# A change to a kernel

A Trainium2 kernel in raw Bass. Each change is traced through the code before it is run; then its result is given, and at the end why.

## The inputs

From the reference program:

~~~python
D_MODEL = 1024
BATCH = 1
SEQ = 256
DEPTH = 2
LRU_WIDTH = D_MODEL // 2
LRU_BLOCKS = 8
LRU_BLOCK = LRU_WIDTH // LRU_BLOCKS
CONV_WIDTH = 4
LRU_C = 8.0
RET_HEADS = 8
RET_DIM = 64
RET_WIDTH = RET_HEADS * RET_DIM
RET_CHUNK = 128
RET_THETA = 10000.0
AB_IN = 2 * LRU_WIDTH + 4 * RET_WIDTH
AB_OUT = LRU_WIDTH + RET_WIDTH
NSA_HEADS = 16
NSA_KV_GROUPS = 4
NSA_HEAD_DIM = 64
NSA_REP = NSA_HEADS // NSA_KV_GROUPS
KV_WIDTH = NSA_KV_GROUPS * NSA_HEAD_DIM
CMP_LEN = 32
CMP_STRIDE = 16
SLC_LEN = 64
SLC_TOPK = 16
WINDOW = 512
NSA_QBLOCK = 32
ROPE_THETA = 500000.0
ROT_DIM = NSA_HEAD_DIM // 4
NSA_IN = NSA_HEADS * NSA_HEAD_DIM + 6 * KV_WIDTH + 3 * NSA_HEADS
FFN_HIDDEN = ((8 * D_MODEL // 3 + 255) // 256) * 256
EPS = 1e-6
NEG = -1e30
BIG = 1e30
N_EVEN = (DEPTH + 1) // 2
N_ODD = DEPTH // 2
GRID_W = 64
CTX_LEN = 256
HEAD_DIM = 64
BRANCH_W = 256
N_BRANCH = 4
A_Q_HEADS = 4
A_KV_HEADS = 2
D_Q_HEADS = 4
D_KV_HEADS = 2
FNET_GROUPS = 4
SGU_GROUPS = 4
GROUP_W = 64
def setup_inputs(seed=0):
    out = dict(first_inputs(seed))
    for name, value in second_inputs(seed + 1).items():
        if name != "x":
            out[name + "_2"] = value
    return out
def setup_inputs(seed=0):
    import zlib
    import numpy as np
    out = dict(_drawn_inputs(seed))
    spreads = {}
    factors = {'attn_norm': 4.966,
     'conv_b': 2.922,
     'gate_a_b': 8.0,
     'gate_x_b': 8.0,
     'cmp_pe_k': 8.0,
     'cmp_pe_v': 32.118,
     'ffn_norm': 5.9,
     'final_norm': 5.69,
     'ctx_2': 4.615,
     'norm_w_2': 8.0,
     'b_ada_2': 3.622,
     'qn_a_2': 8.0,
     'kn_a_2': 8.0,
     'qn_d_2': 8.0,
     'kn_d_2': 8.0,
     'sink_d_2': 8.0,
     'b_sp_2': 8.0,
     'b_merge_2': 8.0}
    for name, (base, spread) in spreads.items():
        noise = np.random.default_rng([zlib.crc32(name.encode()), seed]).standard_normal(out[name].shape)
        drawn = base * np.exp(spread * noise) if base else spread * noise
        out[name] = jnp.asarray(drawn.astype(out[name].dtype))
    for name, factor in factors.items():
        out[name] = (out[name] * factor).astype(out[name].dtype)
    return out
~~~

## The kernel

This version passes the check below. Parts that the changes do not touch are left out, as marked.

~~~python
import numpy as np
import concourse.bass as bass
from concourse import mybir
from contextlib import ExitStack
import itertools
F32 = mybir.dt.float32
F32R = mybir.dt.float32r
BF16 = mybir.dt.bfloat16
ALU = mybir.AluOpType
ACT = mybir.ActivationFunctionType
# ... lines 11 to 17 stand in the diff
HI, LO = 48, 112
SWAPPED = ("hq", "hk", "nks", "nkw", "nq0", "nq1", "nq2", "nq3", "k0", "k1")
# ... lines 20 to 22 left out
class Signal:
    def __init__(self, sem):
        self.sem, self.n, self.value = sem, 0, {}
    def tick(self, name=None):
        self.n += 1
        if name is not None:
            self.value[name] = self.n
        return self.sem, 1
    def mark(self, name):
        self.value[name] = self.n
    def now(self):
        return self.sem, self.n
    def of(self, name):
        return self.sem, self.value[name]
class Counting(Signal):
    def of(self, name):
        return self.sem, self.value.get(name, 1)
class Banks:
# ... lines 41 to 44 left out
        self.next, self.holds, self.turns = 0, [None] * 8, {}
    def take(self, name, n=1, among=None):
# ... lines 47 to 52 left out
        gone = {}
# ... lines 54 to 62 left out
    def emptied(self, name, signal):
        self.empty.setdefault(name, {})[signal.sem] = signal.n
# ... lines 65 to 84 left out
def build(nc, A, out):
    ctx = ExitStack()
    with ctx:
        def sb(name, cols, dt=F32):
            return ctx.enter_context(nc.sbuf_tensor(name, [128, cols], dt))
        def sem(name):
            return ctx.enter_context(nc.semaphore(name))
        PL, PN = _params_layout()
        CL, CN = _consts_layout()
# ... lines 94 to 98 left out
        ring = sb("ring", NSLOT * SLOT)
        par = sb("par", PN)
        con = sb("con", CN)
        sb("before_x", 88)
        X = sb("X", 4096)[:, :].rearrange("p (k n) -> p k n", k=8)
# ... lines 104 to 108 left out
        XH, XL = XX[:, 0], XX[:, 1]
# ... lines 110 to 112 left out
        MOD = sb("MOD", 100)
# ... lines 114 to 124 left out
        s_pe, s_ve, s_ac, s_gp = sem("tensor_did"), sem("vector_did"), sem("scalar_did"), sem("gpsimd_did")
        s_stage = [sem(f"stage_landed{j}") for j in range(NSTAGE)]
        s_hi, s_lo = sem("weight_high"), sem("weight_low")
        s_slot = [sem(f"ring_landed{i}") for i in range(NSLOT)]
        s_const = [sem(f"const_landed{i}") for i in range(6)]
        s_x = [sem(f"x_landed{i}") for i in range(4)]
        s_quarter = [sem(f"quarter_landed{i}") for i in range(4)]
# ... lines 132 to 137 stand in the diff
            return par[:, a:a + n]
        def C(name, i=0, n=None):
            a, m = CL[name]
            return con[:, a + i:a + (m if n is None else i + n)]
        def view(at, cols, shape=None, **dims):
            v = arena[:, at:at + cols]
            return v.rearrange(shape, **dims) if shape else v
        four, two = dict(shape="p (a n) -> p a n", a=4), dict(shape="p (a n) -> p a n", a=2)
        eight = dict(shape="p (a n) -> p a n", a=8)
        ident = C("ident")
        SQ0, SQ1 = view(0, 2048, **eight), view(2048, 2048, **eight)
        SQC = C("decay").rearrange("p (k n) -> p k n", k=8)
        RT = SM[:, 256:512]
        MODS = [MOD[:, 48 * l:48 * l + 48].rearrange("p (m v) -> p m v", v=2) for l in range(2)]
        first, cut = CL["bones2"][0] + 2, CL["decay"][0]
        NOW, CTX = slice(0, 256), slice(256, 512)
# ... lines 154 to 175 left out
        def quarter(j):
            src, raw, hi, lo, _ = half(j // 2)
            return [v[:, j % 2 * 512:j % 2 * 512 + 512] for v in (src, raw, hi, lo)]
        def load(e, m):
            src, raw, _, _, j = half(m)
# ... lines 181 to 185 left out
            e.dma_start(raw, src).then_inc(s_stage[j], 16)
        def high(e, m):
# ... lines 188 to 191 left out
            e.activation(hi, raw, ACT.Copy).then_inc(s_hi, 1)
# ... lines 193 to 205 left out
        class Chunk:
# ... lines 207 to 211 left out
            def arrive(self, e, k):
                m = 2 * self.n + 1 + (k >= self.blocks // 2)
                if m > self.come:
                    self.come = m
                    if m > 2:
# ... lines 217 to 223 stand in the diff
        def ring_load(e, rings, name, src):
            n, i, cols = rings.n, rings.n % NSLOT, src.shape[-1]
            rings.n += 1
            if n >= NSLOT:
                e.wait_ge(*(ve if n - NSLOT in ROWS else pe).of(f"ring{n - NSLOT}"))
            e.dma_start(ring[:, i * SLOT:i * SLOT + cols], src).then_inc(s_slot[i], 16)
        def ring_take(e, rings, cols, shape, **dims):
            while rings.n in ROWS:
                rings.n += 1
            n, i = rings.n, rings.n % NSLOT
            rings.n += 1
            e.wait_ge(s_slot[i], 16 * (n // NSLOT + 1))
            return ring[:, i * SLOT:i * SLOT + cols].rearrange(shape, **dims), n
        def tile(e, name, n=1, among=None):
            ap, gone = banks.take(name, n, among)
            for s, v in gone:
                e.wait_ge(s, v)
            return ap
        def product(e, dst, w, k, cols, xh, xl, start, stop, turned=False):
# ... lines 243 to 251 left out
        def features(e, dst, w, c, name, x=None, xs=NOW, parts=(XH, XL)):
            for k in range(8):
                if x:
                    x(k)
                last = product(e, dst, w, k, slice(c, c + 128), parts[0][:, k, xs], parts[1][:, k, xs], k == 0, k == 7)
            last.then_inc(*pe.tick(name))
        def rows(e, dst, w, t, cols, name, x=None, base=0, parts=(XH, XL)):
            xs = slice(base + t * 128, base + t * 128 + 128)
            for k in range(8):
                if x:
                    x(k)
                last = product(e, dst, w, k, cols, parts[0][:, k, xs], parts[1][:, k, xs], k == 0, k == 7, turned=True)
# ... lines 264 to 330 left out
        def adapted_vector(e, p, src, gain, shift, inv, t, xs, hold=None):
# ... lines 332 to 351 left out
        def run(*work):
            work = list(work)
            while work:
                work = [g for g in work if next(g, g) is not g]
        def meet(e, *names):
            for s, n in zip((pe, ve, ac, gp), names * 4):
                e.wait_ge(*s.of(n))
# ... lines 359 to 390 left out
        def parts_scalar(e, p, src, ready, ks=range(8)):
# ... lines 392 to 458 left out
        def hybrid_tensor(e, flow, rings):
# ... lines 460 to 531 left out
            rms = rms_tensor(e, "hn", H.cat, lambda k: (e.wait_ge(s_const[2], 16), e.wait_ge(*ac.of(f"hn.sq{k}"))))
# ... lines 533 to 694 left out
            e.tensor_tensor(H.cos, C("rcos"), RT, ALU.mult).then_inc(*ve.tick())
# ... lines 696 to 763 left out
        def hybrid_scalar(e, flow):
# ... lines 765 to 807 left out
            for t in range(4):
                e.wait_ge(*ve.of(f"h.xr{t // 2}"))
                e.activation(H.conv[:, t, :], H.xr[:, t, 0:256], ACT.Identity, scale=P("conv_w", t * 4),
                             bias=P("conv_b", t)).then_inc(*ac.tick(f"h.tap{t}"))
# ... lines 812 to 823 left out
            for j in range(2):
                for g, dst, bias in ((0, H.gr, "ga_b"), (1, H.gi, "gx_b")):
                    e.wait_ge(*pe.of(f"h.gate{g}{j}"))
                    for h in range(2):
                        e.activation(dst[:, 2 * j + h, :], banks[f"h.gate{g}{j}"][:, h * 256:(h + 1) * 256], ACT.Sigmoid,
                                     bias=P(bias, 2 * j + h)).then_inc(*ac.tick(f"h.gate{g}{j}"))
# ... lines 830 to 878 left out
        def hybrid_sync(e, flow, rings):
            xT = A["xT"].rearrange("p (k n) -> p k n", k=8)
            ms = list(flow.ahead())
            for j in range(4):
                e.dma_start(X[:, 2 * j:2 * j + 2, NOW], xT[:, 2 * j:2 * j + 2, :]).then_inc(s_x[j], 16)
                src, raw, _, _ = quarter(j)
# ... lines 885 to 898 left out
        def ffn_tensor(e, flow, l, beside):
            p = f"f{l}"
            rms = rms_tensor(e, p, SQ0, lambda k: e.wait_ge(*ac.of(f"{p}.sq{k}")))
# ... lines 902 to 928 left out
        def ffn_vector(e, flow, l, q, beside):
# ... lines 930 to 962 left out
            rows = iter([(t, v) for t in range(9, 14) for v in range(2)] if l == 0 else [])
# ... lines 964 to 966 left out
            for m in range(8):
# ... lines 968 to 974 left out
                e.tensor_tensor(X[:, m, NOW], banks[f"{p}.w2.{m}"][:, 0:256], X[:, m, NOW], ALU.add).then_inc(
# ... lines 976 to 982 left out
        def ffn_scalar(e, flow, l, q, beside):
            p = f"f{l}"
            def high(c):
                e.wait_ge(*ve.of(f"{p}.hh.{c}"))
                for k in (2 * c, 2 * c + 1):
                    e.activation(hidden(k)[:, 0, :], F.hh[c % 3][:, k % 2, :], ACT.Copy).then_inc(*ac.tick(f"{p}.yh{k}"))
            for c in range(11):
# ... lines 990 to 992 left out
                high_next(e, flow)
                if c == 0:
# ... lines 995 to 1013 stand in the diff
                    if m + j == 0:
                        high(10)
# ... lines 1016 to 1019 left out
                else:
# ... lines 1021 to 1023 left out
                    e.activation(SQ1[:, m, :], X[:, m, NOW], ACT.Square, scale=P("final_norm", m)).then_inc(
                        *ac.tick(f"n00.sq{m}"))
                next(beside, None)
            ac.mark(f"{p}.end")
# ... lines 1028 to 1037 stand in the diff
                e.tensor_tensor(F.sg[c % 3], F.sg[c % 3], spread(RT, 2, 256), ALU.mult).then_inc(*gp.tick(f"{p}.gate{c}"))
            for m in range(8):
                next(beside, None)
            gp.mark(f"{p}.end")
# ... lines 1042 to 1048 stand in the diff
                    e.dma_start(X[:, :, CTX], A["ctxT"].rearrange("p (k n) -> p k n", k=8)).then_inc(s_const[5], 16)
        class Unit:
# ... lines 1051 to 1077 left out
        def evenly(N, steps):
            return [-(-(n + 1) * steps // (N + 3)) + -n * steps // (N + 3) for n in range(N + 3)]
        def attend_tensor(e, p, units, S, T, scores, values, beside, steps, last=None, behind=iter(())):
            N, NT = len(units), len(T)
            def turn(n):
                u, s = units[n], probs(S, n, units[n])
                b = tile(e, f"{p}.turn{n}", 2 if u.nj * u.heads > 4 else 1, (4,))
                e.wait_ge(*ve.of(f"{p}.scaled{n}"))
                if u.packed:
                    t = e.transpose(b[0:u.kp, 0:128], s.rearrange("p q h j -> p (q h j)"), ident)
                for jt in range(0 if u.packed else u.nj):
                    for i in range(u.heads):
                        c = (jt * u.heads + i) * 128
                        t = e.transpose(b[0:u.kp, c:c + 128], s[:, i // u.hh, i % u.hh, jt * 128:jt * 128 + u.kp], ident)
                t.then_inc(*pe.tick(f"{p}.turn{n}"))
            scores(0)
            for n in range(N + 3):
                if n + 1 < N:
                    scores(n + 1)
                if n >= 3:
                    values(n - 3, T[(n - 3) % NT])
                for _ in range(steps[n]):
                    next(beside, None)
                if N - 1 <= n <= N and last:
                    last(n - N + 1)
                if 1 <= n <= N:
                    turn(n - 1)
                for _ in range(steps[n]):
                    next(behind, None)
            if last:
                last(2)
            run(beside)
            run(behind)
        def attend_vector(e, p, units, S, T, finish, beside, steps, share):
# ... lines 1112 to 1158 left out
        def turned(e, signal, p, n, u, T, a, z):
# ... lines 1160 to 1162 left out
            dst, src = T[n % len(T)][0:u.kp, a:z], banks[f"{p}.turn{n}"][0:u.kp, a:z]
            if signal is ve:
                e.tensor_copy(dst, src).then_inc(*ve.tick(f"{p}.turned{n}"))
                banks.emptied(f"{p}.turn{n}", ve)
            else:
                e.activation(dst, src, ACT.Copy).then_inc(*ac.tick(f"{p}.turned{n}"))
                banks.emptied(f"{p}.turn{n}", ac)
        def attend_scalar(e, p, units, S, T, beside, steps, share, done=lambda n: None):
            N = len(units)
            def exps(n):
                u, s, v = units[n], probs(S, n, units[n]), scored(p, n, units[n])
                nm, sm, se = [small(n, i, u) for i in range(3)]
                e.wait_ge(*ve.of(f"{p}.max{n}"))
                if n >= 3:
                    e.wait_ge(*pe.of(f"{p}.turn{n - 3}"))
                for q in range(2):
                    for h in range(u.hh):
                        rate = u.rate if isinstance(u.rate, float) else u.rate[:, q, h:h + 1]
                        e.activation(s[:, q, h, :], v[:, q, h, :], ACT.Exp, bias=nm[:, q, h:h + 1], scale=rate,
                                     accum_out=sm[:, q, h:h + 1]).then_inc(*ac.tick(f"{p}.exp{n}"))
                banks.emptied(f"{p}.score{n}", ac)
                if u.sink is not None:
                    e.activation(se, se, ACT.Exp).then_inc(*ac.tick(f"{p}.exp{n}"))
            for n in range(N + 3):
                if n < N:
                    exps(n)
                if n < N:
                    for _ in range(steps[n]):
                        next(beside, None)
                if n >= 3:
                    done(n - 3)
                if 1 <= n <= N:
                    u = units[n - 1]
                    turned(e, ac, p, n - 1, u, T, 0, min(u.turned, 512) if share else u.turned)
                if n >= N:
                    for _ in range(steps[n]):
# ... lines 1199 to 1212 stand in the diff
            if v == 0:
                e.wait_ge(*ac.of(f"m.rows{l}"))
# ... lines 1215 to 1217 left out
            e.scalar_tensor_tensor(out=(M.spent, w)[v], in0=w, scalar=1.0, in1=M.rows[:, v, :], op0=ALU.mult, op1=ALU.mult,
                                   accum_out=MODS[0][:, t, v:v + 1]).then_inc(*ve.tick(f"m.row{t}"))
            if v == 1 and t % 2 == 1:
# ... lines 1221 to 1285 stand in the diff
        N.bufk, N.bufv = [view(5120 + 960 * n, 960, "p (l n) -> p l n", l=16) for n in range(2)]
        N.vs, N.vw = [view(7040 + 512 * n, 512, "p (t c) -> p t c", t=2) for n in range(2)]
        N.ks, N.kw = [view(8064 + 512 * n, 512, **two) for n in range(2)]
        N.gk = view(10112, 60)
        N.kcT, N.kct = [view(10232 + 32 * n, 32, **two) for n in range(2)]
        N.gvp = view(13298, 656)
        N.vcs = view(10322, 512, "p (i d) -> p i d", i=8)
        N.Tc = view(10834, 128)
        N.gt = view(11090, 96, "p (t c) -> p t c", t=2)
        N.pe2 = view(11186, 64)
        N.S = [view(11250 + 1024 * n, 1024) for n in range(3)]
        N.w2 = view(14340, 128, "p (a c) -> p a c", a=2)
# ... lines 1298 to 1305 stand in the diff
        def nsa_value(n):
            it, t2, f, _ = N.at[n]
            return banks[f"n.value{it}{t2}{f}"][:, 0:256].rearrange("p (h n) -> p h n", h=2)
        N.part, N.value = nsa_part, nsa_value
# ... lines 1310 to 1321 left out
        def nsa_tensor(e, flow, rings):
            rms = rms_tensor(e, "nn", SQ0, lambda k: e.wait_ge(*ac.of(f"nn.sq{k}")))
# ... lines 1324 to 1376 left out
                at = 80 * i - 16 * (i % 4)
                t = e.matmul(b[0:64, i * 64:i * 64 + 64], N.gvp[:, at:at + 64], w2[:, 1, :], start=True, stop=True)
# ... lines 1379 to 1388 stand in the diff
                    e.wait_ge(*ve.of("nkc.roped"))
                    e.wait_ge(*gp.of("nkw.roped"))
# ... lines 1391 to 1394 left out
                scores_tensor(e, "n", n, N.units[n], lambda h: N.q[:, t2 * 4 + 2 * f + h, it * 128:it * 128 + 128],
                              (N.kcT, N.ks, N.kw)[br][:, t2, 0:N.units[n].J])
            held = {}
            def values(n, T):
# ... lines 1399 to 1420 left out
            def begin(j, ks):
# ... lines 1422 to 1424 left out
                for k in ks:
                    e.wait_ge(*ve.of(f"n.x{N.last[k // 2]}"))
                    t = product(e, held["b"][:, j * 512:j * 512 + 256], w, k, slice(j * 128, j * 128 + 128), XH[:, k, NOW],
                                XL[:, k, NOW], k == 0, k == 7)
                return t
# ... lines 1430 to 1436 stand in the diff
            held["out"].done()
            residual_tensor(e, flow, "n", "nsa_out", None, 1)
            pe.mark("n.end")
        def nsa_vector(e, flow):
            def blocks():
                e.wait_ge(s_pe2, 48)
                for src, dst, what in ((N.kc, N.bufk, 0), (N.vc, N.bufv, 1)):
                    for g in range(4):
                        r = slice((g % 2) * 64, (g % 2) * 64 + 64)
                        for a in range(2):
                            for lh in range(2):
# ... lines 1448 to 1451 left out
                                e.tensor_tensor(dst[a * 64:a * 64 + 64, lh * 8:lh * 8 + 8, g * 15:g * 15 + 15], sv[:, a],
                                                pv.to_broadcast([64, 8, 15]), ALU.add).then_inc(*ve.tick("n.blocks"))
                                yield
            rms, work = rms_vector(e, "nn"), blocks()
# ... lines 1456 to 1501 left out
            e.wait_ge(*gp.of("n.zero"))
# ... lines 1503 to 1509 left out
            kc = N.kcT[:, :, 0:15]
            e.tensor_tensor(kc, kc, spread(C("ecos"), 2, 15), ALU.mult).then_inc(*ve.tick())
# ... lines 1512 to 1529 stand in the diff
                    e.wait_ge(*ac.of(f"n.xh{n}"))
# ... lines 1531 to 1537 stand in the diff
            e.wait_ge(*pe.of("f0.end"))
            e.dma_start(N.pe2[0:64, :], A["pe"]).then_inc(s_pe2, 16)
            e.dma_start(N.pe2[64:128, :], A["pe"]).then_inc(s_pe2, 16)
            e.dma_start(view(14340, 128), A["cmp_w2"]).then_inc(s_pe2, 16)
# ... lines 1542 to 1567 left out
            e.wait_ge(*gp.of("n.zero"))
# ... lines 1569 to 1572 left out
            sums = banks["n.cv"][0:64, 0:60].rearrange("p (g a n) -> p g a n", g=4, a=1).to_broadcast([64, 4, 2, 15])
            e.activation(N.gvp[0:64, 0:640].rearrange("p (g a c) -> p g a c", g=4, a=2)[:, :, :, 0:15], sums,
                         ACT.Gelu_apprx_tanh).then_inc(*ac.tick("n.cv"))
# ... lines 1576 to 1591 stand in the diff
            rms_gpsimd(e, "nn")
            for v in (N.vcs, N.Tc, N.gk, N.gvp, N.kcT):
                e.wait_ge(*gp.now())
                e.memset(v, 0.0).then_inc(*gp.tick("n.zero"))
# ... lines 1596 to 1600 left out
            gp.mark("n.end")
        def nsa_ahead(e, rings):
# ... lines 1603 to 1611 stand in the diff
                yield
# ... lines 1613 to 1620 stand in the diff
            return lambda k: MODS[l][:, 8 + k, v:v + 1]
        def shift2(l, v):
            return lambda k: MODS[l][:, k, v:v + 1]
        SHIFT = MODS[1][:, 0:8, 0:1].to_broadcast([128, 8, 2])
        def context_tensor(e):
            rms = rms_tensor(e, "n01", SQC, lambda k: e.wait_ge(*ac.of(f"n01.sq{k}")))
# ... lines 1627 to 1630 left out
        def context_vector(e):
# ... lines 1632 to 1639 left out
            work = adapted_vector(e, "n01", X[:, :, CTX], gain2(0, 1), shift2(0, 1), banks["n01.inv"][:, 0:256], SQC, CTX,
# ... lines 1641 to 1644 left out
        def context_scalar(e):
# ... lines 1646 to 1651 left out
            e.wait_ge(*pe.of("f1.up"))
            work = adapted_scalar(e, "n01", shift2(0, 1), SQC, CTX)
# ... lines 1654 to 1689 left out
        def final_vector(e, flow):
            e.tensor_tensor(B.gain, MODS[0][:, 8:16, 0], P("final_norm", 0, 8), ALU.mult).then_inc(*ve.tick("fn.gain"))
# ... lines 1692 to 1696 left out
            e.tensor_scalar(B.m[:, 0:2], b[:, 0:2], EPS, None, ALU.add).then_inc(*ve.tick())
# ... lines 1698 to 1703 left out
            e.tensor_scalar(B.m[:, 2:4], B.u, EPS, None, ALU.add).then_inc(*ve.tick("fn.mean"))
# ... lines 1705 to 1716 left out
            for k in range(8):
                e.scalar_tensor_tensor(out=X[:, k, NOW], in0=X[:, k, NOW], scalar=P("final_norm", k),
                                       in1=banks["fn.inv1"][:, 0:256], op0=ALU.mult, op1=ALU.mult).then_inc(*ve.tick("fn.x"))
            banks.emptied("fn.inv1", ve)
        def final_scalar(e, flow):
            e.wait_ge(*pe.of("fn.sums1"))
# ... lines 1723 to 1729 stand in the diff
            e.tensor_tensor(B.r, B.m, C("mhalf", 0, 4), ALU.pow).then_inc(*gp.tick("fn.pow"))
        WS, WQ = SM[:, 520:524], SM[:, 524:528]
        def late_vector(e, L, br):
# ... lines 1733 to 1741 left out
            e.tensor_scalar(WQ[:, 2 * br:2 * br + 2], WS[:, 2 * br:2 * br + 2], P("qkn", L.l * 4 + br * 2), None,
                            ALU.mult).then_inc(*ve.tick(f"{p}.late"))
        def late_scalar(e, L, br):
            p = f"k{L.l}{br}"
            e.wait_ge(*ve.of(f"{p}.late"))
            for a in range(2):
                q = L.R[br][:, a, 0:256]
                e.activation(L.S3[br][:, a, 0:256], q, ACT.Square, bias=WS[:, 2 * br + a:2 * br + a + 1]).then_inc(
                    *ac.tick(f"{p}.sq"))
                e.wait_ge(*ac.now())
                e.activation(q, q, ACT.Identity, scale=P("qkn", L.l * 4 + br * 2),
                             bias=WQ[:, 2 * br + a:2 * br + a + 1]).then_inc(*ac.tick(f"{p}.raw"))
        def adapted(v):
            return f"n1{v}", shift2(1, v), ((SQ0, view(12288, 2048, **eight))[v], (NOW, CTX)[v])
        def between_vector(e, flow, L):
# ... lines 1757 to 1769 left out
            work = adapted_vector(e, p, X[:, :, CTX], gain2(1, 1), shift, banks["n11.inv"][:, 0:256], t, xs, "n11.inv")
# ... lines 1771 to 1774 left out
        def between_scalar(e, flow, L):
# ... lines 1776 to 1786 left out
            work = adapted_scalar(e, p, shift, t, xs)
# ... lines 1788 to 1840 left out
        MERGED = (0, 3, 2, 1)
# ... lines 1842 to 1861 left out
        def early_tensor(e, flow, L):
            norms = [rms_tensor(e, f"n1{v}", SQM[v], lambda k, v=v: e.wait_ge(*ac.of(f"n1{v}.sq{k}"))) for v in range(2)]
            steps = {(0, 1, 0): norms, (0, 1, 4): norms, (1, 0, 1): norms[:1], (1, 1, 4): norms[1:]}
# ... lines 1865 to 2083 left out
        def outer_tensor(e, flow, L, c, r, beside=None):
# ... lines 2085 to 2320 left out
        def gate_scalar(e, L, n):
# ... lines 2322 to 2326 left out
            e.activation(L.SG[n % 2], banks[f"g{l}.{m}.{i}"][:, 0:L.NT], ACT.Sigmoid,
                         bias=P("b_merge", l * 32 + MERGED[i] * 8 + m)).then_inc(*ac.tick(f"g{l}.{m}.{i}"))
# ... lines 2329 to 2372 left out
        def layer_tensor(e, flow, rings, L):
# ... lines 2374 to 2376 left out
            def scores(n):
# ... lines 2378 to 2383 left out
            def values(n, T):
# ... lines 2385 to 2437 left out
        def layer_vector(e, flow, L):
            l, NT = L.l, L.NT
            e.tensor_scalar(L.nsink, P("sink", l * 4, 4), -1.0, None, ALU.mult).then_inc(*ve.tick())
# ... lines 2441 to 2443 left out
            def finish(n):
# ... lines 2445 to 2455 left out
            for c in range(4):
                for i in range(4):
# ... lines 2458 to 2461 left out
                    for m in (2 * c, 2 * c + 1):
# ... lines 2463 to 2465 left out
                        if i == 0:
                            e.tensor_tensor(L.M[:, m, :], y, s, ALU.mult).then_inc(*ve.tick(f"y{l}.{m}.{i}"))
# ... lines 2468 to 2471 left out
                                e.wait_ge(*gp.of(f"u{l}.{n - 4}"))
                            e.tensor_tensor(u, y, s, ALU.mult).then_inc(*ve.tick(f"y{l}.{m}.{i}"))
# ... lines 2474 to 2479 stand in the diff
                e.tensor_tensor(EX[:, 1, :, 256:258], SHIFT, EX[:, 0, :, 256:258].bitcast(F32), ALU.subtract).then_inc(*ve.tick())
            for c in range(4):
                low_next(e, flow)
                for j in range(2):
                    m = 2 * c + j
                    e.wait_ge(*pe.of(f"o{l}.{m}"))
                    for v in range(NT // 256):
                        xs = slice(v * 256, v * 256 + 256)
                        e.scalar_tensor_tensor(out=X[:, m, xs], in0=banks[f"o{l}.{m}"][:, xs],
                                               scalar=MODS[l][:, 16 + m, v:v + 1], in1=X[:, m, xs], op0=ALU.mult,
                                               op1=ALU.add).then_inc(*ve.tick(f"o{l}.{m}.{v}"))
# ... lines 2491 to 2497 left out
        def layer_scalar(e, flow, L):
# ... lines 2499 to 2506 left out
            for c in range(4):
                for i in range(4):
# ... lines 2509 to 2512 left out
                    for m in (2 * c, 2 * c + 1):
                        if n > 1:
                            gate_scalar(e, L, n)
                        if i == 3:
                            e.wait_ge(*gp.of(f"u{l}.{n}"))
                            e.activation(L.MH[:, m, :], L.M[:, m, :], ACT.Copy).then_inc(*ac.tick(f"M{l}.xh{m}"))
# ... lines 2519 to 2524 stand in the diff
                if l == 0:
                    for m in (2 * c, 2 * c + 1):
                        e.wait_ge(*ve.of(f"o{l}.{m}.0"))
                        e.activation(EX[:, 0, m, 0:256], X[:, m, NOW], ACT.Copy, scale=gain2(1, 0)(m)).then_inc(
# ... lines 2529 to 2534 left out
        def layer_gpsimd(e, L):
# ... lines 2536 to 2546 left out
            for c in range(4):
                for i in range(4):
                    for m in (2 * c, 2 * c + 1):
                        if i > 0:
                            e.wait_ge(*ve.of(f"y{l}.{m}.{i}"))
                            e.wait_ge(*gp.now())
                            e.tensor_tensor(L.M[:, m, :], L.M[:, m, :], L.T2[n % 2], ALU.add).then_inc(*gp.tick(f"u{l}.{n}"))
                        if i == 3 and m % 2 == 0:
# ... lines 2555 to 2560 stand in the diff
            if l == 1:
                e.wait_ge(*pe.of("early"))
            ring_load(e, rings, f"sp_{l}", A[f"sp_{l}"])
# ... lines 2564 to 2571 stand in the diff
            hybrid_tensor(e, flow, rings)
            ffn_tensor(e, flow, 0, iter(()))
# ... lines 2574 to 2620 left out
        banks = Banks(psum)
        pe, ve, ac, gp = [Counting(s) for s in (s_pe, s_ve, s_ac, s_gp)]
# ... lines 2623 to 2625 left out
        pe, ve, ac, gp = [Signal(s) for s in (s_pe, s_ve, s_ac, s_gp)]
        for signal, before in zip((pe, ve, ac, gp), counted):
# ... lines 2628 to 2651 left out
def constants():
    CL, CN = _consts_layout()
# ... lines 2654 to 2697 left out
    end = np.arange(15) * 16 + 31
    vis = end[None, None, :] <= (np.arange(2)[:, None, None] * 128 + i[None, :, None])
    before = np.where(i[None, :] >= i[:, None], 0.0, NEG)
# ... lines 2701 to 2720 left out
def kernel(**inputs):
    import concourse.bacc as _bacc
    from concourse.bass_utils import run_bass_kernel_spmd as _run
    I = {k: np.asarray(v) for k, v in inputs.items()}
    def cols(w, c=256):
        K, N = w.shape
# ... lines 2727 to 2739 left out
    arr = {"xT": tokens(I["x"][0]), "ctxT": tokens(I["ctx_2"][0]), "consts": constants()}
# ... lines 2741 to 2753 left out
    put("b_ada", tiles(I["b_ada_2"]))
    put("norm_w2", tiles(I["norm_w_2"]))
# ... lines 2756 to 2778 left out
    arr["nsa_in"] = cols(w[:, order.ravel()])
    g = np.zeros((1, 128, 8, 256), np.float32)
    g[0, :, :, 0:48] = w[:, 2560:].reshape(8, 128, 48).transpose(1, 0, 2)
    arr["nsa_gates"] = g.reshape(1, 128, 2048)
    arr["nsa_out"] = cols(I["nsa_w_out"][0][qcols])
    arr["pe"] = np.ascontiguousarray(np.concatenate([I["cmp_pe_k"][0].T, I["cmp_pe_v"][0].T], 1))
    arr["cmp_1"] = np.concatenate([I[f"cmp_{n}_w1"][0].reshape(16, 128, 64).transpose(1, 0, 2).reshape(128, 1024)
                                   for n in "kv"], 1)
    arr["cmp_w2"] = np.zeros((128, 128), np.float32)
# ... lines 2788 to 2795 stand in the diff
        w = I["w_in_2"][l]
        order = np.arange(2816)
# ... lines 2798 to 2800 left out
        for h in list(range(0, 8)) + list(range(12, 16)):
            order[h * 64:h * 64 + 64] = order[h * 64:h * 64 + 64][partners(32)]
        arr[f"in_{l}"] = cols(w[:, order])
        arr[f"out_{l}"] = cols(I["w_out_2"][l])
# ... lines 2805 to 2824 left out
    arr = {k: np.ascontiguousarray(v) for k, v in arr.items()}
    A = {k: nc.dram_tensor(k, v.shape, mybir.dt.from_np(v.dtype), kind="ExternalInput").ap() for k, v in arr.items()}
# ... lines 2827 to 2831 left out
~~~

## The check

Each version is built for the chip and then run in the instruction-level simulator with its race detector on. The run must end, and the outputs must be finite and agree with the reference within bounds. A version can fail by a data race, a semaphore race, a deadlock, NaN or inf, wrong values, a read of memory that it has not written, or a refusal by the build. The simulator fills memory that was never written with NaN and refuses most reads of bytes that still belong to an earlier tile. The race detector takes semaphore waits and drains, with what follows from them, as order. Queue order serves between TensorE's matmuls and transposes, except in the row-tile case below; on another engine it does not order a compute instruction's write after an earlier compute instruction's read, whatever the distance. It also counts as data races, when nothing orders them, two engines on one PSUM bank and 32-partition quadrant, reads included; two matmuls from different row tiles of one tiling mode into one bank and quadrant; and two Pool instructions in which different Q7 cores both read or both write the same 16 partitions, the cores being counted from each operand's start partition. A wait on an engine's compute instruction covers its earlier compute instructions. Most reads of SBUF or PSUM bytes last written under another tensor's name are refused, padding included.

## Change 1, to the kernel above

~~~diff
--- before.py
+++ after.py
@@ -11,7 +11,7 @@
 AX = mybir.AxisListType
 EPS = 1e-6
 NSLOT = 3
-FNET = 28, 31
+FNET = 16, 19
 SLOT = 2048
 NSTAGE = 4
 ARENA = 18608
@@ -132,6 +132,7 @@
         s_pe2 = sem("pe_landed")
         s_out = sem("out_landed")
         s_rows = sem("vector_rows_landed")
+        s_tile = [sem(f"late_tile_landed{i}") for i in range(2)]
         s_swap = {name: sem(f"swapped_{name}") for name in SWAPPED}
         def P(name, i=0, n=1):
             a = PL[name][0] + i
@@ -217,7 +218,7 @@
                         e.wait_ge(s_lo, m - 2)
             def done(self):
                 pe.mark(f"chunk{self.n}")
-        ROWS = list(range(1, 8)) + list(range(21, 26))
+        ROWS = list(range(1, 8)) + list(range(9, 14))
         class Ring:
             def __init__(self):
                 self.n, self.names = 0, []
@@ -995,19 +996,16 @@
                     inverse_scalar(e, p)
                     if l == 0:
                         meet(e, *["h.end"] * 4)
-                        rows_load(e)
+                        rows_load(e, M.rows)
                     else:
-                        rows_silu(e, l)
+                        rows_silu(e, l, M.rows)
                 e.wait_ge(*ve.of(f"{p}.up.{c}"))
                 e.activation(F.sg[c % 3], F.sg[c % 3], ACT.Silu).then_inc(*ac.tick(f"{p}.silu{c}"))
                 if l + c == 0:
-                    rows_silu(e, l)
+                    rows_silu(e, l, M.rows)
                 if l + c == 0:
                     e.activation(identM, ident, ACT.Copy).then_inc(*ac.tick())
                     e.activation(MK[:, 128:416], C("masks"), ACT.Copy).then_inc(*ac.tick("masks"))
-                    e.wait_ge(*gp.of("m.zero"))
-                    e.activation(M.c[:, :, 0:2], P("cvec", 0, 16).rearrange("p (k v) -> p k v", v=2), ACT.Silu).then_inc(
-                        *ac.tick("m.c"))
             for m in range(8):
                 for j, _ in enumerate(down_chunks(m)):
                     high_next(e, flow)
@@ -1028,10 +1026,6 @@
         def ffn_gpsimd(e, l, beside):
             p = f"f{l}"
             rms_gpsimd(e, p)
-            if l == 0:
-                e.wait_ge(*ve.of("h.end"))
-                e.wait_ge(*gp.now())
-                e.memset(M.c, 0.0).then_inc(*gp.tick("m.zero"))
             for c in range(11):
                 e.wait_ge(*ac.of(f"{p}.silu{c}"))
                 e.wait_ge(*gp.now())
@@ -1042,7 +1036,7 @@
         def ffn_sync(e, flow, l, ahead):
             for c in range(22 + 11):
                 load_next(e, flow)
-                if c in ((0, 1, 2, 9, 13, 17, 21, 27, 30), (0, 1, 2, 9, 13))[l]:
+                if c in ((0, 1, 2, 9, 13, 17, 21, 27), (0, 1, 2, 9, 13))[l]:
                     next(ahead)
                 if l == 0 and c == 8:
                     e.wait_ge(*ve.of("h.end"))
@@ -1199,14 +1193,14 @@
                         next(beside, None)
             run(beside)
         M = Box()
-        M.c = C("decay", 0, 256).rearrange("p (k v) -> p k v", v=32)
-        M.buf = [C("decay", 256 + 256 * n, 256) for n in range(2)]
-        M.rows, M.spent = view(2048, 2048, **two), C("decay", 768, 1024)
-        def rows_load(e):
-            e.dma_start(M.rows, A["cvecs"].rearrange("p (v n) -> p v n", v=2)).then_inc(s_rows, 16)
-        def rows_silu(e, l):
+        M.rows, M.spent = view(2048, 2048, **two), C("decay", 0, 1024)
+        M.late, M.gone = view(14336, 2048, **two), con[:, CL["rcos"][0]:CL["rcos"][0] + 1024]
+        M.tile = [view(16384 + 1024 * n, 1024) for n in range(2)]
+        def rows_load(e, dst):
+            e.dma_start(dst, A["cvecs"].rearrange("p (v n) -> p v n", v=2)).then_inc(s_rows, 16)
+        def rows_silu(e, l, dst):
             e.wait_ge(s_rows, 16 + 16 * l)
-            e.activation(M.rows, M.rows, ACT.Silu).then_inc(*ac.tick(f"m.rows{l}"))
+            e.activation(dst, dst, ACT.Silu).then_inc(*ac.tick(f"m.rows{l}"))
         def modulation_row(e, l, t, v):
             n = ROWS[t // 2]
             w = ring[:, n % NSLOT * SLOT + t % 2 * 1024:n % NSLOT * SLOT + t % 2 * 1024 + 1024]
@@ -1221,65 +1215,31 @@
                 ve.mark(f"ring{n}")
             if v == 1 and t == 23:
                 modulation_ends(e, 0)
+        def late_load(e, t):
+            if t >= 2:
+                e.wait_ge(*ve.of(f"m.late{t - 2}"))
+            e.dma_start(M.tile[t % 2], A["ada_1"][t]).then_inc(s_tile[t % 2], 16)
+        def modulation_late(e, t):
+            w = M.tile[t % 2]
+            e.wait_ge(*ac.of("m.rows2"))
+            e.wait_ge(s_tile[t % 2], 16 * (t // 2 + 1))
+            if 0 < t < 16:
+                e.wait_ge(*ve.of(f"m.late{t - 1}"))
+            for v in range(2) if t < 16 else (0,):
+                e.scalar_tensor_tensor(out=M.gone if t < 16 and v == 0 else w, in0=w, scalar=1.0, in1=M.late[:, v, :], op0=ALU.mult,
+                                       op1=ALU.mult, accum_out=MODS[1][:, t, v:v + 1]).then_inc(*ve.tick(f"m.late{t}"))
+            if t == 23:
+                modulation_ends(e, 1)
         def modulation_ends(e, l):
             bias, nw = [v.rearrange("p (m a) -> p m a", a=1).to_broadcast([128, n, 2])
-                        for v, n in ((P("b_ada", 24 * l, 24), 24), (P("norm_w2", 8 * l, 8), 8))]
+                        for v, n in ((P("b_ada", 24 * l, 16), 16), (P("norm_w2", 8 * l, 8), 8))]
             e.wait_ge(*ve.now())
-            e.tensor_tensor(MODS[l], MODS[l], bias, ALU.add).then_inc(*ve.tick())
+            for v in range(2 - l):
+                e.tensor_tensor(MODS[l][:, 16:24, v], MODS[l][:, 16:24, v], P("b_ada", 24 * l + 16, 8), ALU.add).then_inc(*ve.tick())
+            e.tensor_tensor(MODS[l][:, 0:16, :], MODS[l][:, 0:16, :], bias, ALU.add).then_inc(*ve.tick())
             e.wait_ge(*ve.now())
             e.scalar_tensor_tensor(out=MODS[l][:, 8:16, :], in0=MODS[l][:, 8:16, :], scalar=1.0, in1=nw, op0=ALU.add,
                                    op1=ALU.mult).then_inc(*ve.tick(f"m.{l}"))
-        def modulation_tensor(e, rings):
-            for c in range(12):
-                w, n = ring_take(e, rings, 2048, "p (g k c) -> p g k c", g=4, k=2)
-                if c % 4 == 0:
-                    b = tile(e, f"m.{c // 4}", 1, (7,))
-                if c == 0:
-                    e.wait_ge(*ac.of("m.c"))
-                for k in range(2):
-                    for g in range(4):
-                        t = e.matmul(b[32 * g:32 * g + 32, 0:256], M.c[:, c % 4 * 2 + k, :], w[:, g, k, :],
-                                     start=c % 4 + k == 0, stop=c % 4 + k == 4)
-                t.then_inc(*pe.tick(f"m.{c // 4}"))
-                pe.mark(f"ring{n}")
-                yield
-        def modulation_turns(e):
-            for c in range(12):
-                if c % 4 == 3:
-                    u = c // 4
-                    b = tile(e, f"m.v{u}", 1, (7,))
-                    e.wait_ge(*ac.of(f"m.{u}"))
-                    for j in range(2):
-                        t = e.transpose(b[:, 128 * j:128 * j + 128], M.buf[u % 2][:, j * 128:(j + 1) * 128], ident)
-                    t.then_inc(*pe.tick(f"m.v{u}"))
-                yield
-        def modulation_vector(e):
-            for c in range(12):
-                if c % 4 == 3:
-                    u = c // 4
-                    m = u * 8
-                    to = MODS[1][:, m:m + 8, :].rearrange("p (g j) v -> p j g v", j=2)
-                    bias = P("b_ada", 24 + m, 8).rearrange("p (g j a) -> p j g a", j=2, a=1).to_broadcast([128, 2, 4, 2])
-                    e.wait_ge(*pe.of(f"m.v{u}"))
-                    e.tensor_tensor(to, banks[f"m.v{u}"][:, 0:256].rearrange("p (j g v) -> p j g v", j=2, g=4)[:, :, :, 0:2],
-                                    bias, ALU.add).then_inc(*ve.tick())
-                    banks.emptied(f"m.v{u}", ve)
-                    if u == 2:
-                        nw = P("norm_w2", 8, 8).rearrange("p (m a) -> p m a", a=1).to_broadcast([128, 8, 2])
-                        e.wait_ge(*ve.now())
-                        e.scalar_tensor_tensor(out=MODS[1][:, 8:16, :], in0=MODS[1][:, 8:16, :], scalar=1.0, in1=nw,
-                                               op0=ALU.add, op1=ALU.mult).then_inc(*ve.tick("m.1"))
-                yield
-        def modulation_scalar(e):
-            for c in range(12):
-                if c % 4 == 3:
-                    u = c // 4
-                    e.wait_ge(*pe.of(f"m.{u}"))
-                    if u > 1:
-                        e.wait_ge(*pe.of(f"m.v{u - 2}"))
-                    e.activation(M.buf[u % 2], banks[f"m.{u}"][:, 0:256], ACT.Copy).then_inc(*ac.tick(f"m.{u}"))
-                    banks.emptied(f"m.{u}", ac)
-                yield
         N = Box()
         N.q, N.tmp = view(0, 2048, **eight), view(2048, 2048, **eight)
         N.kc, N.vc = [view(4096 + 512 * n, 512, **two) for n in range(2)]
@@ -1298,8 +1258,7 @@
         N.T = [N.Tc] + [view(4096 + 1024 * n, 1024) for n in range(2)]
         N.units, N.at = [], []
         N.last = (14, 17, 20, 23)
-        N.steps = [1, 1, 1] + evenly(21, 7)
-        N.later = [n + (i in (2, 4)) for i, n in enumerate(N.steps)]
+        N.steps = [int(n in (2, 4)) for n in range(27)]
         def nsa_part(v, n):
             it, t2, f, _ = N.at[n]
             return v[:, 4 * t2 + 2 * f:4 * t2 + 2 * f + 2, it * 128:it * 128 + 128]
@@ -1379,10 +1338,6 @@
             t.then_inc(*pe.tick("n.vcs"))
             e.wait_ge(*ve.of("n.kcT"))
             rope_tensor(e, "nkc", N.kcT[:, :, 0:15], 2, C("p8"), n=15)
-            beside, turns = modulation_tensor(e, rings), modulation_turns(e)
-            for _ in range(2):
-                next(beside)
-                next(turns)
             def scores(n):
                 it, t2, f, br = N.at[n]
                 if n == 0:
@@ -1430,7 +1385,7 @@
             def last(i):
                 for j, ks in (((0, (0, 1, 2, 3)),), ((1, (0, 1, 2, 3)),), ((0, (4, 5)), (1, (4, 5))))[i]:
                     begin(j, ks)
-            attend_tensor(e, "n", N.units, N.S, N.T, scores, values, beside, N.steps, last, turns)
+            attend_tensor(e, "n", N.units, N.S, N.T, scores, values, iter(()), N.steps, last)
             for j in range(2):
                 t = begin(j, range(6, 8))
             t.then_inc(*pe.tick("n.begun"))
@@ -1512,18 +1467,10 @@
             e.wait_ge(*ve.now())
             e.tensor_tensor(kc, kc, N.kct[:, :, 0:15], ALU.add).then_inc(*ve.tick("nkc.roped"))
             e.wait_ge(*ac.of("n.gates"))
-            def later(work):
+            def later():
                 for c in (2, 3):
-                    for _ in range(2):
-                        next(work)
-                        yield
                     rope(c)
                     yield
-                yield from work
-            beside = modulation_vector(e)
-            for _ in range(2):
-                next(beside)
-            beside = later(beside)
             def finish(n):
                 it, t2, f, br = N.at[n]
                 if br == 2:
@@ -1531,7 +1478,7 @@
                     e.tensor_tensor(N.part(XL, n), N.value(n), N.part(XH, n).bitcast(F32), ALU.subtract).then_inc(
                         *ve.tick(f"n.x{n}"))
                     banks.emptied(f"n.value{it}{t2}{f}", ve)
-            attend_vector(e, "n", N.units, N.S, N.T, finish, beside, N.later, True)
+            attend_vector(e, "n", N.units, N.S, N.T, finish, later(), N.steps, True)
             residual_vector(e, flow, "n", "f1", "n.begun")
             ve.mark("n.end")
         def nsa_scalar(e, flow):
@@ -1576,16 +1523,13 @@
             banks.emptied("n.cv", ac)
             exchange("n.q2", N.q[:, 4:6, :], 4)
             exchange("n.q3", N.q[:, 6:8, :], 6)
-            beside = modulation_scalar(e)
-            for _ in range(2):
-                next(beside)
             def done(n):
                 if N.at[n][3] == 2:
                     e.wait_ge(*pe.of(f"n.value{n}"))
                     e.activation(N.part(XH, n), N.value(n), ACT.Copy).then_inc(*ac.tick(f"n.xh{n}"))
-            attend_scalar(e, "n", N.units, N.S, N.T, beside, N.steps, True, done)
+            attend_scalar(e, "n", N.units, N.S, N.T, iter(()), N.steps, True, done)
             e.wait_ge(*gp.of("n.end"))
-            rows_load(e)
+            rows_load(e, M.rows)
             residual_scalar(e, flow, "n", "f1", ((ve, 23),))
             ac.mark("n.end")
         def nsa_gpsimd(e):
@@ -1603,9 +1547,8 @@
             for j in range(7):
                 ring_load(e, rings, f"rows{j}", A["ada_0"][j])
                 yield
-            for name, src in (("cmp_1", A["cmp_1"]), ("ada0", A["ada_1"][0])):
-                ring_load(e, rings, name, src)
-                yield
+            ring_load(e, rings, "cmp_1", A["cmp_1"])
+            yield
         def final_ahead(e, rings):
             for j in range(7, 12):
                 ring_load(e, rings, f"rows{j}", A["ada_0"][j])
@@ -1613,8 +1556,6 @@
         def nsa_sync(e, flow, rings):
             for c in range(11):
                 load_next(e, flow)
-            for c in range(1, 12):
-                ring_load(e, rings, f"ada{c}", A["ada_1"][c])
             for c in range(4):
                 load_next(e, flow)
         def gain2(l, v):
@@ -1723,7 +1664,10 @@
             e.activation(B.wide[1], banks["fn.sums1"][:, 0:256], ACT.Copy).then_inc(*ac.tick("fn.part1"))
             banks.emptied("fn.sums1", ac)
             high_next(e, flow)
+            meet(e, *["f1.end"] * 4)
+            rows_load(e, M.late)
             run(adapted_scalar(e, "n00", shift2(0, 0), SQ0, NOW))
+            rows_silu(e, 2, M.late)
         def final_gpsimd(e):
             e.wait_ge(*ve.of("fn.mean"))
             e.wait_ge(*gp.now())
@@ -2474,6 +2418,8 @@
                         banks.emptied(f"y{l}.{m}.{i}", ve)
                         if i == 3 and m % 2:
                             merged_low(e, ve, L, m)
+                        if l == 0 and n < 24:
+                            modulation_late(e, n)
                         n += 1
             if l == 0:
                 e.wait_ge(*ac.of("early.shift"))
@@ -2519,6 +2465,7 @@
                         n += 1
             if l == 0:
                 e.wait_ge(*pe.of("l0.merged"))
+                e.wait_ge(*ve.of("m.1"))
                 e.activation(EX[:, 0, :, 256:258], SHIFT, ACT.Copy).then_inc(*ac.tick("early.shift"))
             for c in range(4):
                 high_next(e, flow)
@@ -2555,6 +2502,7 @@
                             merged_low(e, gp, L, m)
                         n += 1
             gp.mark(f"l{l}.end")
+        LATER = [5 * p // 4 + 2 for p in range(11)]
         def layer_sync(e, flow, rings, l):
             for c in range(8 + 2):
                 load_next(e, flow)
@@ -2564,8 +2512,14 @@
             ring_load(e, rings, f"bsp_{l}", A[f"bsp_{l}"])
             load_next(e, flow)
             ring_load(e, rings, f"fnet_{l}", A[f"fnet_{l}"])
+            if l == 0:
+                late_load(e, 0)
+                late_load(e, 1)
             for c in range(20 + 4):
                 load_next(e, flow)
+                if l == 0 and c in LATER:
+                    for j in range(2):
+                        late_load(e, 2 * LATER.index(c) + 2 + j)
         def tensor(e):
             flow, rings = Stream(), Ring()
             banks.restart()
@@ -2788,8 +2742,7 @@
     arr["cmp_w2"][0:64, 0:64] = I["cmp_k_w2"][0][:, partners(16)]
     arr["cmp_w2"][0:64, 64:128] = I["cmp_v_w2"][0]
     arr["ada_0"] = np.ascontiguousarray(I["w_ada_2"][0].T.reshape(12, 2, 128, 1024).transpose(0, 2, 1, 3)).reshape(12, 128, 2048)
-    arr["ada_1"] = np.ascontiguousarray(I["w_ada_2"][1].reshape(4, 2, 128, 3, 4, 256).transpose(3, 0, 2, 4, 1, 5)).reshape(
-        12, 128, 2048)
+    arr["ada_1"] = np.ascontiguousarray(I["w_ada_2"][1].T).reshape(24, 128, 1024)
     arr["cvecs"] = np.ascontiguousarray(np.broadcast_to(np.concatenate([I["c_2"][0], I["c_ctx_2"]])[None], (128, 2048)))
     hd = np.concatenate([np.arange(h * 64, h * 64 + 64) for h in (0, 2, 1, 3)])
     for l in range(2):
~~~

### Trace

1. The hunks in order.
 - `FNET` becomes 16, 19.
 - `s_tile` adds two semaphores.
 - `ROWS` becomes 1..7 and 9..13.
 - `ffn_scalar` passes `M.rows` explicitly and drops the `M.c` activation.
 - `ffn_gpsimd` drops the `M.c` memset.
 - `ffn_sync` loses index 30 for l = 0.
 - `M.spent` moves to decay 0..1024; `M.late` (arena 14336..16384), `M.gone` (con from `rcos`) and `M.tile` (arena 16384..18432) are new.
 - `rows_load` and `rows_silu` take a destination.
 - `late_load` and `modulation_late` are new; `modulation_ends` splits its bias add.
 - The four `modulation_*` generators go, along with their PSUM bank 7 tiles.
 - `N.steps` and `later` shrink, and the attend calls lose `beside`.
 - `nsa_ahead` and `nsa_sync` drop the ada loads.
 - `final_scalar` loads and activates `M.late`.
 - `layer_vector` calls `modulation_late`; `layer_scalar` waits on `m.1`; `layer_sync` issues `late_load`.
 - The host reshapes `ada_1` to (24, 128, 1024).

2. Ring numbering. Do the removed loads leave `ROWS` and `FNET` consistent? With slot 0 taken first, rows 0..6 are loads 1..7, `cmp_1` is 8 and rows 7..11 are 9..13. Then `sp_0` is 14, `bsp_0` 15, `fnet_0` 16, and `sp_1`, `bsp_1`, `fnet_1` are 17, 18, 19. `FNET` matches. Load 8 waits on `ve.of("ring5")`, since 5 is in `ROWS`. Load 14 waits on `ve.of("ring11")`. `ring_take` skips `ROWS` names, so the tensor side reads 0, 8, 14 and so on. Counts agree.

3. `ffn_sync` calls `next(ahead)` at eight indices for l = 0: seven rows plus `cmp_1`. The generator has eight yields, so it does not run out. For l = 1 there are five indices and five rows. Closed.

4. `s_rows`. The three `rows_load` calls reach 16, 32, 48, and `rows_silu` waits for 16 + 16·l with l = 0, 1, 2. Each earlier count is waited for on the scalar queue before the next load is issued there. No two increments overlap, so this semaphore holds.

5. Shapes. `M.late` is [128, 2, 1024], and `M.late[:, v, :]` matches `w` [128, 1024]. `A["ada_1"][t]` is [128, 1024]. Arena end is 16384 + 2048 = 18432, below 18608. In `modulation_ends`, `MODS[l][:, 16:24, v]` and `P(.., 8)` are both [128, 8]; the 16-column bias matches `MODS[l][:, 0:16, :]`. For l = 1 only v = 0 of rows 16..23 is written, and only v = 0 gets the bias. The printed residual reads `MODS[l][:, 16 + m, v:v + 1]` for v below NT // 256. The width of layer 1 is on left-out lines; nothing printed contradicts one column group.

6. `late_load` trips. Before the 24-step loop: t = 0 and 1, no wait. `LATER` is 2, 3, 4, 5, 7, 8, 9, 10, 12, 13, 14. At c = 2 come t = 2, 3; at c = 7, t = 10, 11; at c = 14, t = 22, 23. Each waits for `m.late{t - 2}`. The name is re-ticked by v = 1, so the recorded value is that of the last use of the tile, which orders the DMA after the vector reads. The semaphore value 16·(t // 2 + 1) gives 16 for t = 0 and 192 for t = 23, twelve DMAs per tile. One DMA at a time is in flight per semaphore. Closed.

7. Could these loads deadlock with `load_next`? The sync queue stalls at t until vector reaches n = t - 2, and vector needs weights already loaded for that step. The stream order is in lines left out. No cycle can be shown from the printed lines.

8. `modulation_late`, trip t = 0. The waits are `ac.of("m.rows2")` and `s_tile[0]` ≥ 16. The loop then has v in 0, 1:
 - v = 0: `out=M.gone`, `in0=w`, reading all 4096 bytes per partition of tile 0.
 - v = 1: the `out=` choice falls to `w`, with `in0=w`, so it overwrites the same 4096 bytes.
 Is there a wait between the two? The loop body is a single `scalar_tensor_tensor` with its `then_inc`; there is none. The condition `if 0 < t < 16` stands before the loop and is not met at t = 0.

9. Does vector queue order cover it? The check states that, on an engine other than TensorE, queue order does not order a write after an earlier read, whatever the distance. The Trainium skill's VectorE page likewise says that the drain between DVE operations is a start-to-start gap and not a data-visibility fence. The v = 1 write to `w` and the v = 0 read of `w` thus have no semaphore or drain between them. In `late_scalar`, by contrast, the Square that reads `q` is followed by `e.wait_ge(*ac.now())` before `q` is rewritten.

10. Middle trip t = 9: the wait on `ve.of("m.late8")` orders the `M.gone` rewrite after trip 8, but it again precedes both v instructions, so tile 1 has the same pair. At t = 16..23 only v = 0 runs, with `out=w`; it reads and writes `w` in one instruction, and its only predecessor on that tile is behind the DMA's wait. Thus the fault is in t = 0..15.

11. Could a hidden line serve? The hunk prints `modulation_late` whole. `modulation_row` differs in that v = 0 and v = 1 come from separate calls, with three lines left out ahead of the instruction; those lines cannot order the new loop.

12. Remaining places. `final_scalar` meets all `f1.end` marks before loading `M.late`. The tile DMAs on the sync queue have no such printed meeting of their own, and the other users of arena 16384 onward are left out. `M.gone` covers 1024 columns from `rcos`, whose neighbours are also left out. The scalar wait on `m.1` comes before the copy of `SHIFT`, and vector waits for `early.shift` before its subtraction, so the `MODS[1]` reads are ordered.

13. Weighing. Counts, shapes and semaphores agree. The unordered write of `w` after the read of `w` within one trip is present on every schedule, and first at t = 0. The values would probably be right, since v = 0 starts first, but the race detector should report this pair as a data race.

Verdict before the run: it fails with a data race (chance of passing: 10 in 100).

### Result

The version passed the check. It also gave the right result on a Trainium2 chip.

## Why change 1 passed

A near version deadlocked:

~~~text
DeadlockException: Deadlock detected!
simulate(): machine quiescent with 27 timeline(s) still parked — deadlock:
  core 0 I-12340: parked on SemWait { wait: SyncWait { sync_type: semaphore, id: 111, ant_name: Some("ring_landed1"), wait_mode: sem_ge_imm, wait_value: Some(160), wait_reg: None }, receive_overhead_ns: 7 }
  core 0 I-14755: parked on SemWait { wait: SyncWait { sync_type: semaphore, id: 100, ant_name: Some("tensor_did"), wait_mode: sem_ge_imm, wait_value: Some(347), wait_reg: None }, receive_overhead_ns: 4 }
[cut]
~~~

From that version to this one:

~~~diff
--- before.py
+++ after.py
@@ -12,5 +12,5 @@
 EPS = 1e-6
 NSLOT = 3
-FNET = 28, 31
+FNET = 16, 19
 SLOT = 2048
 NSTAGE = 4
~~~

The easiest place to break is the ring count, which the code fixes. Rows take loads 1..7 and 9..13, `cmp_1` is 8, and the twelve removed `ada` loads pull `fnet_0` and `fnet_1` down from 28 and 31 to 16 and 19. `FNET = 16, 19` follows that.

The near version left `FNET = 28, 31`. `ring_take` has the form `e.wait_ge(s_slot[i], 16 * (n // NSLOT + 1))`. For n = 28 the slot is 28 % 3 = 1 and the value is 16 · 10 = 160, exactly the `ring_landed1` wait that I-12340 is parked on. Slot 1 receives loads 1, 4, 7, 10, 13, 16 and 19, so it ends at 112 at most. The wait on `tensor_did` for 347 is likely a consequence. The lines that use `FNET` are not printed, but the number 160 ties it to load 28.

The pair the forecast blamed, in `modulation_late`, was accepted. Whether anything orders it for the detector is not shown. Both instructions carry `accum_out`, which the Trainium skill's page on VectorE describes as a main instruction plus an accumulator read; that read stands between the two main instructions, but neither that page nor a printed line says that it orders them. The chip run gave the right result.

The trace in hindsight. Step 10's conclusion, a fault in t = 0..15, was not borne out by the run. Step 8's "there is none" is right about printed waits, and step 9's unordered pair follows from it; step 10 turned that into a fault in t = 0..15, which the check did not report. The VectorE page says that an operation with `accum_out` is two instructions. Its rule for held instructions does not by itself order the pair, since it needs operands whose start quadrants change, and all of these start at partition 0. The page passage step 9 cited concerns stale reads after a write, not a write after a read. It also compared the pair with `late_scalar`, a ScalarE wait. That the detector would report the pair was assumed.

Step 13's forecast of a data race therefore overclaimed. Step 2 was right and did close the real risk, with 14 to 19 and 16 and 19 recounting correctly, but it did not state the wait value that a stale `FNET` would give. Step 7 left possible deadlock open, and the run closes it for this version.

To carry over. When loads are removed from a ring with numbered slots, recompute every constant that names a load and the semaphore value it implies.
